# A change to a kernel

A Trainium2 kernel in Tile. Each change is traced through the code before it is run; then its result is given, and at the end why.

## The inputs

From the reference program:

~~~python
D_MODEL = 1024
BATCH = 1
SEQ = 1024
DEPTH = 1
DEC_BATCH = 1
DEC_SEQ = 1024
PAST_LEN = 128
F_WIDTH = D_MODEL
F_GROUPS = 4
F_GROUP_DIM = F_WIDTH // F_GROUPS
H_WIDTH = D_MODEL
H_ORDER = 2
N_DIR = 2
SHORT_CONV = 3
FILT_EMB = 33
FILT_BANDS = (FILT_EMB - 1) // 2
FILT_HIDDEN = 64
N_BRANCH = 2
RMS_EPS = 1e-6
DECAY_TARGET = 1e-2
FAST_DECAY_PCT = 0.3
SLOW_DECAY_PCT = 1.5
PROJ_COLS = 2 * F_WIDTH + (H_ORDER + 1) * H_WIDTH + H_WIDTH + N_BRANCH * D_MODEL
kernel_name = "fourier_hyena_gated_encoder"
_drawn_inputs = setup_inputs
def setup_inputs(seed: int = 0) -> dict:
    key = jax.random.key(seed)
    ks = jax.random.split(key, 20)
    f32 = jnp.float32
    nrm = lambda k, shape, s: jax.random.normal(k, shape, f32) * s
    base_decay = jnp.abs(jnp.linspace(math.log(DECAY_TARGET) / FAST_DECAY_PCT,
                                      math.log(DECAY_TARGET) / SLOW_DECAY_PCT,
                                      H_WIDTH, dtype=f32))
    decay = jnp.broadcast_to(base_decay, (DEPTH, N_DIR, H_ORDER, H_WIDTH))
    decay = decay + nrm(ks[11], (DEPTH, N_DIR, H_ORDER, H_WIDTH), 0.1)
    return {
        "x_prompt": nrm(ks[0], (BATCH, SEQ, D_MODEL), 1.0),
        "x_sample": nrm(ks[1], (DEC_BATCH, DEC_SEQ, D_MODEL), 1.0),
        "g_pre": 1.0 + nrm(ks[2], (DEPTH, D_MODEL), 0.02),
        "w_in": nrm(ks[3], (DEPTH, D_MODEL, PROJ_COLS), D_MODEL ** -0.5),
        "w_short": nrm(ks[4], (DEPTH, SHORT_CONV, 3 * H_WIDTH), SHORT_CONV ** -0.5),
        "filt_w1": nrm(ks[5], (DEPTH, FILT_EMB, FILT_HIDDEN), FILT_EMB ** -0.5),
        "filt_b1": nrm(ks[6], (DEPTH, FILT_HIDDEN), 0.1),
        "filt_freq1": 1.0 + nrm(ks[7], (DEPTH, FILT_HIDDEN), 0.05),
        "filt_w2": nrm(ks[8], (DEPTH, FILT_HIDDEN, FILT_HIDDEN), FILT_HIDDEN ** -0.5),
        "filt_b2": nrm(ks[9], (DEPTH, FILT_HIDDEN), 0.1),
        "filt_freq2": 1.0 + nrm(ks[10], (DEPTH, FILT_HIDDEN), 0.05),
        "filt_w3": nrm(ks[12], (DEPTH, FILT_HIDDEN, N_DIR * H_ORDER * H_WIDTH),
                       FILT_HIDDEN ** -0.5),
        "filt_decay": decay,
        "hyena_d": nrm(ks[13], (DEPTH, H_ORDER, H_WIDTH), 0.1),
        "w_fourier_out": nrm(ks[14], (DEPTH, F_WIDTH, D_MODEL), F_WIDTH ** -0.5),
        "w_hyena_out": nrm(ks[15], (DEPTH, H_WIDTH, D_MODEL), H_WIDTH ** -0.5),
        "b_merge": nrm(ks[16], (DEPTH, N_BRANCH * D_MODEL), 0.01),
        "w_out": nrm(ks[17], (DEPTH, D_MODEL, D_MODEL), D_MODEL ** -0.5),
        "g_post": 1.0 + nrm(ks[18], (DEPTH, D_MODEL), 0.02),
    }
def setup_inputs(seed=0):
    import zlib
    import numpy as np
    out = dict(_drawn_inputs(seed))
    spreads = {}
    factors = {'w_short': 4.295,
     'filt_w1': 6.69,
     'filt_b1': 8.0,
     'filt_freq1': 8.0,
     'filt_w2': 6.327,
     'filt_b2': 8.0,
     'filt_freq2': 8.0,
     'filt_w3': 6.168,
     'filt_decay': 8.0,
     'hyena_d': 3.872,
     'w_hyena_out': 4.272,
     'b_merge': 8.0,
     'g_post': 12.266,
     'w_fourier_out': 3.627}
    for name, (base, spread) in spreads.items():
        noise = np.random.default_rng([zlib.crc32(name.encode()), seed]).standard_normal(out[name].shape)
        drawn = base * np.exp(spread * noise) if base else spread * noise
        out[name] = __import__('jax').numpy.asarray(drawn.astype(out[name].dtype))
    for name, factor in factors.items():
        out[name] = (out[name] * factor).astype(out[name].dtype)
    return out
~~~

## The kernel

This version passes the check below. Parts that the changes do not touch are left out, as marked.

~~~python
import math
from contextlib import ExitStack
import numpy as np
import concourse.bass as bass
import concourse.tile as tile
from concourse import mybir
F32 = mybir.dt.float32
F32R = mybir.dt.float32r
I32 = mybir.dt.int32
AF = mybir.ActivationFunctionType
ALU = mybir.AluOpType
MUL, ADD, SUB = ALU.mult, ALU.add, ALU.subtract
P = 128
D = 1024
L = 1024
NB = 2
C8 = math.sqrt(0.5)
RMS_EPS = 1e-6
BANDS = 16
def _round12(x):
    u = np.ascontiguousarray(x, np.float32).view(np.uint32).astype(np.uint64)
    lsb = (u >> 12) & 1
    u = (u + 0x7FF + lsb) & 0xFFFFF000
    return u.astype(np.uint32).view(np.float32)
def _hl(x):
    h = _round12(x)
    l = _round12(x - h.astype(np.float64))
    return np.ascontiguousarray(np.stack([h, l], axis=1))
PAIRS = [(0, 0), (4, 0), (1, 0), (1, 1), (2, 0), (2, 1), (3, 0), (3, 1)]
def _tables():
# ... lines 31 to 64 left out
    tp = np.arange(258)
# ... lines 66 to 71 left out
    ae = np.zeros((2, 2, 258))
    ae[0, 0] = ae[1, 1] = 1.0 - 2.0 * (tp % 2)
    t["c_alt"] = ae.astype(np.float32).reshape(2, 2 * 258)
    c = np.arange(P)
# ... lines 76 to 87 left out
    f32 = np.float32
    pos = np.arange(L, dtype=f32)
    tn = pos / f32(L - 1)
    bands = np.linspace(1e-4, BANDS - 1, BANDS, dtype=f32)
    ang = (f32(2.0 * math.pi) * pos / f32(L))[:, None] * bands[None]
    z = np.concatenate([tn[:, None], np.cos(ang), -np.sin(ang)], axis=-1).astype(f32)
    order = []
    for m in range(4):
        order.append(256 * m + 128 + np.arange(P))
        order.append(256 * m + 127 - np.arange(P))
    order = np.concatenate(order)
    t["c_z"] = np.ascontiguousarray(z[order].T)
    v = np.zeros((P, 14), f32)
    v[:, 0:8] = -tn[order].reshape(8, P).T
# ... lines 102 to 108 left out
    t["c_vec"] = v
    t["c_id"] = np.eye(P, dtype=f32)
    return t
NH = 6
NF = 8
IOFF = {}
_o = 0
for _pi, (_f1, _hf) in enumerate(PAIRS):
    IOFF[_pi] = _o
    _o += 256 if _f1 == 0 else (512 if _f1 == 4 else 384)
INVW = _o
GROUPS = [(0, (0, 1)), (2, (4, 5)), (1, (2, 3)), (3, (6, 7))]
KOFF = {0: 0, 1: 6, 2: 10, 3: 14}
class Rooms:
    FIRST = ("q", "w3", "t1", "dec", "db", "x", "yl", "yh")
    def __init__(self, first, rest):
        self.first, self.rest = first, rest
    def tile(self, shape, dtype, tag, name, bufs):
        return (self.first if tag in self.FIRST else self.rest).tile(shape, dtype, tag=tag, name=name, bufs=bufs)
class K:
    def __init__(self, tc, a, dbg=None):
        self.tc, self.nc, self.a = tc, tc.nc, a
        self.dbg = dbg or {}
    def split(self, h, l, src, eng="pool", heng="act"):
        nc = self.nc
        if heng == "act":
            nc.scalar.copy(h, src)
        else:
            nc.vector.tensor_copy(h, src)
        self.sub(eng, l, src, h)
    def stt(self, eng, out, a, s, b, op0=MUL, op1=ADD):
        self.nc.vector.scalar_tensor_tensor(out, a, s, b, op0=op0, op1=op1)
    def tt(self, eng, out, a, b, op):
        e = self.nc.gpsimd if eng == "pool" else self.nc.vector
        e.tensor_tensor(out, a, b, op=op)
    def add(self, eng, out, a, b):
        self.tt(eng, out, a, b, ADD)
    def sub(self, eng, out, a, b):
        self.tt(eng, out, a, b, SUB)
    def mul(self, eng, out, a, b):
        self.tt(eng, out, a, b, MUL)
    def mm(self, out, lhsT, rhs, start, stop):
        self.nc.tensor.matmul(out, lhsT, rhs, start=start, stop=stop)
    def setup(self, ctx):
        tc, nc, a = self.tc, self.nc, self.a
        self.cp = cp = ctx.enter_context(tc.tile_pool(name="cp", bufs=1))
        self.ps = ctx.enter_context(tc.tile_pool(name="ps", bufs=2, space=bass.MemoryType.PSUM))
        self.dr = ctx.enter_context(tc.tile_pool(name="dr", bufs=1, space=bass.MemoryType.DRAM))
        def ld(name, shape, src, eng=nc.sync):
            t = cp.tile(shape, F32, name=name)
            eng.dma_start(t, src)
            return t
        self.ident = ld("ident", [P, P], a["c_id"])
        self.gpre = ld("gpre", [P, 8], a["g_pre"])
        self.vec = cp.tile([P, 14], F32, name="vec")
        self.th = cp.tile([P, 48], F32, name="th")
        self.wsh = cp.tile([P, 72], F32, name="wsh")
        self.bm = cp.tile([P, 16], F32, name="bm")
        self.invn = cp.tile([P, 16], F32, name="invn")
        self.ones = cp.tile([P, 2], F32, name="ones")
        nc.gpsimd.memset(self.ones, 1.0)
        dr = self.dr
        def dt(name, shape, dtype=F32):
            return dr.tile(shape, dtype, name=name)
        self.d_h = dt("d_h", [P, L])
        self.d_x = [[dt(f"d_x{b}_{k}", [P, L]) for k in range(8)] for b in range(NB)]
        self.d_fz = [[dt(f"d_fz{b}_{k}", [P, L]) for k in range(8)] for b in range(NB)]
# ... lines 176 to 178 left out
    def psum(self, tag, bufs, name):
        return self.ps.tile([P, 512], F32, tag=tag, name=name, bufs=bufs)
    def rstd(self, pool, out, ss, n):
        nc = self.nc
        m = pool.tile([P, n], F32, tag="rs_m", name="rs_m")
        t = pool.tile([P, n], F32, tag="rs_t", name="rs_t")
        nc.vector.tensor_scalar(m, ss, 1.0 / D, RMS_EPS, op0=MUL, op1=ADD)
        nc.vector.tensor_scalar(out.bitcast(I32), m.bitcast(I32), -0.5, float(0x5F3759DF), op0=MUL, op1=ADD)
        if n == 1:
            nc.vector.tensor_scalar(m, m, -0.5, None, op0=MUL)
            for _ in range(3):
                nc.vector.scalar_tensor_tensor(t, out, m, out, op0=MUL, op1=MUL)
                nc.vector.scalar_tensor_tensor(out, t, 1.5, out, op0=ADD, op1=MUL)
            return
        for _ in range(3):
            nc.vector.tensor_tensor(t, out, out, op=MUL)
            nc.vector.tensor_tensor(t, t, m, op=MUL)
            nc.vector.tensor_scalar(t, t, -0.5, 1.5, op0=MUL, op1=ADD)
            nc.vector.tensor_tensor(out, out, t, op=MUL)
    def sin_of(self, pool, out, src_ps, f, b, n):
        nc = self.nc
        y = pool.tile([P, 512], F32, tag=f"pp{n}", name="sy", bufs=1)
        k = pool.tile([P, 512], F32, tag=f"qp{n}", name="sk", bufs=1)
        nc.vector.tensor_scalar(y, src_ps, b, f, op0=ADD, op1=MUL)
        magic = 12582912.0
        nc.vector.tensor_scalar(k, y, 1.0 / (2 * math.pi), magic, op0=MUL, op1=ADD)
        nc.vector.tensor_scalar(k, k, -magic, None, op0=ADD)
        c1 = 6.28125
        r = 2 * math.pi - c1
        c2 = float(_round12(np.array([r]))[0])
        c3 = r - c2
        for c in (c1, c2, c3):
            self.stt("dve", y, k, -c, y)
        pi = 3.1415925
        nc.vector.tensor_scalar(y, y, pi, -pi, op0=ALU.min, op1=ALU.max)
        nc.scalar.activation(out, y, AF.Sin)
    def hidden(self, px, pf):
        nc, a, cp = self.nc, self.a, self.cp
        def t(shape, tag, dtype=F32):
            return pf.tile(shape, dtype, tag=tag, name=f"hd_{tag}", bufs=1)
        def tx(shape, name):
            return px.tile(shape, F32, tag="eo", name=name, bufs=2)
        z = px.tile([33, L], F32, tag="x", name="hd_z", bufs=3)
        nc.sync.dma_start(z, a["c_z"])
        w1 = t([33, P], "x50")
        w2 = t([64, P], "x51")
        fb = t([P, 4], "ex0")
        nc.sync.dma_start(w1, a["filt_w1"])
        nc.sync.dma_start(w2, a["filt_w2"])
        nc.sync.dma_start(fb, a["filt_fb"])
        h1, h2 = tx([P, L], "hd_1"), tx([P, L], "hd_2")
        for n in range(2):
            sl = slice(512 * n, 512 * n + 512)
            p = self.psum("mm", 4, f"ph1_{n}")
            nc.tensor.matmul(p, w1, z[:, sl], start=True, stop=True)
            self.sin_of(pf, h1[:, sl], p, fb[:, 0:1], fb[:, 1:2], n)
        for n in range(2):
            sl = slice(512 * n, 512 * n + 512)
            p = self.psum("mm", 4, f"ph2_{n}")
            nc.tensor.matmul(p, w2, h1[0:64, sl], start=True, stop=True)
            self.sin_of(pf, h2[:, sl], p, fb[:, 2:3], fb[:, 3:4], n)
        nc.sync.dma_start(self.d_h, h2)
    def xstage(self, b, px, pf, fo):
        nc, a = self.nc, self.a
        ss = px.tile([P, 8], F32, tag="ss", name=f"ss{b}")
        rs = px.tile([P, 8], F32, tag="rs", name=f"rs{b}")
        xs = []
        for m in range(8):
            if b == 0 and m < 6:
                x = pf.tile([P, D], F32, tag=("fA", "fB", "ee0", "ee1", "oo0", "oo1")[m], name=f"x0_{m}", bufs=1)
            else:
                x = px.tile([P, D], F32, tag="x", name=f"x{b}_{m}", bufs=3)
            (nc.sync if m % 2 else nc.scalar).dma_start(x, a[f"x{b}"][m * P:(m + 1) * P, :])
            sq = px.tile([P, D], F32, tag="xg", name="sq", bufs=2)
            nc.scalar.activation(sq, x, AF.Square, accum_out=ss[:, m:m + 1])
            xs.append(x)
        self.rstd(px, rs, ss, 8)
        if b == 0:
            for m in range(8):
                if m % 2:
                    nc.scalar.activation(xs[m], xs[m], AF.Copy, scale=rs[:, m:m + 1])
                else:
                    nc.vector.tensor_scalar(xs[m], xs[m], rs[:, m:m + 1], None, op0=MUL)
        xv = a[f"x{b}"].rearrange("(m p) c -> p m c", p=P)
        for k in range(8):
            if b == 0:
                xk = lambda m: xs[m][:, k * P:(k + 1) * P]
            else:
                xt = px.tile([P, 8, P], F32, tag="x", name=f"xk{b}_{k}", bufs=3)
                nc.sync.dma_start(xt, xv[:, :, k * P:(k + 1) * P])
                nc.vector.tensor_tensor(xt, xt, rs.unsqueeze(2).to_broadcast([P, 8, P]), op=MUL)
                xk = lambda m: xt[:, m]
            xg = px.tile([P, L + 2], F32, tag="xg", name=f"xg{b}_{k}", bufs=2)
            nc.gpsimd.memset(xg[:, L:L + 2], 0.0)
            for n in range(2):
                tp = self.psum("T", 2, "tpx")
                for q in range(4):
                    nc.tensor.transpose(tp[:, q * P:(q + 1) * P], xk(4 * n + q), self.ident)
                nc.scalar.activation(xg[:, 512 * n:512 * n + 512], tp, AF.Copy, scale=self.gpre[:, k:k + 1])
            nc.sync.dma_start(self.d_x[b][k], xg[:, 0:L])
            eo = px.tile([P, 2, 2, 256], F32, tag="eo", name="eo", bufs=2)
            fw = xg[:, 0:512].rearrange("p (a r) -> p r a", r=2)
            bw = xg[:, 1024:512:-1].rearrange("p (a r) -> p r a", r=2)
            self.add("dve", eo[:, 0], fw, bw)
            self.sub("pool" if b else "dve", eo[:, 1], fw, bw)
            self.split(fo["eh"][:, k], fo["el"][:, k], eo, "dve", "act")
            self.split(fo["x5h"][:, k, b:b + 1], fo["x5l"][:, k, b:b + 1], xg[:, 512:513], "dve", "dve")
    def fourier_weights(self, pw, half, late):
        nc, a = self.nc, self.a
        WE = [pw.tile([P, 8, 260], F32R, tag=f"we{i}", name=f"we{i}", bufs=1) for i in range(2)]
        WO = [pw.tile([P, 8, 256], F32R, tag=f"wo{i}", name=f"wo{i}", bufs=1) for i in range(2)]
        for k in range(8):
            w = pw.tile([P, 2, 256], F32, tag="wfv", name="wfv", bufs=2)
            nc.sync.dma_start(w.rearrange("p a b -> p (a b)"), a["w_fv"][k * P:(k + 1) * P, half * 512:half * 512 + 512])
            we = pw.tile([P, 2, 130], F32, tag="wer", name="wer", bufs=2)
            wo = pw.tile([P, 2, 128], F32, tag="wor", name="wor", bufs=2)
            self.add("dve", we[:, :, 1:128], w[:, :, 1:128], w[:, :, 255:128:-1])
            self.sub("pool", wo[:, :, 1:128], w[:, :, 1:128], w[:, :, 255:128:-1])
            nc.vector.tensor_copy(we[:, :, 0:1], w[:, :, 0:1])
            nc.vector.tensor_copy(wo[:, :, 0:1], w[:, :, 0:1])
            nc.vector.tensor_copy(we[:, :, 128:130], w[:, :, 128:129].to_broadcast([P, 2, 2]))
            wef, wof = we.rearrange("p a b -> p (a b)"), wo.rearrange("p a b -> p (a b)")
            self.split(WE[0][:, k], WE[1][:, k], wef, "dve" if late else "pool", "act")
            self.split(WO[0][:, k], WO[1][:, k], wof, "pool", "act")
        return WE, WO
    def mm3(self, out, L_, R_, start, stop):
        self.mm(out, L_[0], R_[0], start, False)
        self.mm(out, L_[0], R_[1], False, False)
        self.mm(out, L_[1], R_[0], False, stop)
    def fourier_half(self, b, half, W, fo, pf):
        nc = self.nc
        WE, WO = W
        def pair(shape, tag):
            return [pf.tile(shape, F32R, tag=f"{tag}{i}", name=f"{tag}{i}", bufs=1) for i in range(2)]
        EE, OO = pair([P, 4, 260], "ee"), pair([P, 4, 256], "oo")
        for m in range(4):
            for e, (W_, n, X_) in enumerate(((WE, 260, EE), (WO, 256, OO))):
                p = self.psum("mm", 4, f"pfv{e}")
                for k in range(8):
                    r, c0 = m // 2, P * (m % 2)
                    self.mm3(p[:, :n], (fo["eh"][:, k, e, r, c0:c0 + P], fo["el"][:, k, e, r, c0:c0 + P]),
                             (W_[0][:, k], W_[1][:, k]), k == 0, k == 7)
                self.split(X_[0][:, m], X_[1][:, m], p[:, :n], "dve", "act")
        p = self.psum("mm", 4, "pfx")
        for k in range(8):
            self.mm3(p[0:2, :260], (fo["x5h"][:, k], fo["x5l"][:, k]), (WE[0][:, k], WE[1][:, k]), k == 0, k == 7)
        X5 = pair([2, 260], "x5")
        self.split(X5[0], X5[1], p[0:2, :260], "dve", "act")
        EX, XX = pair([P, 4, 2], "ex"), pair([2, 2], "xx")
        for i in range(2):
            nc.vector.tensor_copy(EX[i], EE[i].rearrange("p m (g c) -> p m g c", g=2)[:, :, :, 128])
            nc.vector.tensor_copy(XX[i], X5[i].rearrange("p (g c) -> p g c", g=2)[:, :, 128])
        seq = fo["seq"].rearrange("p h (e m c) -> p h e m c", e=2, m=4)
        al = fo["alt"][:, b * 258:b * 258 + 258]
        def stage(np_, data, e, edge, out):
            pe = self.psum("mm", 4, "pse")[0:np_, :258]
            po = self.psum("mm", 4, "pso")[0:np_, :258]
            for m in range(4):
                last = (edge is None and m == 1) or m == 3
                self.mm3(pe if m < 2 else po, data(m), (seq[:, 0, e, m], seq[:, 1, e, m]), m % 2 == 0, last)
                if m == 1 and edge is not None:
                    self.mm(pe, edge[0], al, False, False)
                    self.mm(pe, edge[1], al, False, True)
            ev = pf.tile([P, 258], F32, tag="sev", name="sev", bufs=1)[0:np_]
            st = pf.tile([P, 514], F32, tag="sst", name="sst", bufs=1)[0:np_]
            nc.scalar.copy(ev, pe)
            self.add("dve", st[:, 0:258], ev, po)
            if e == 0:
                self.sub("dve", st[:, 512:257:-1], ev[:, 0:255], po[:, 0:255])
            else:
                self.stt("dve", st[:, 512:257:-1], ev[:, 0:255], -1.0, po[:, 0:255])
            nc.vector.tensor_copy(st[:, 513:514], st[:, 0:1])
            self.split(out[0], out[1], st, "dve", "act")
        PX = pair([2, 514], "px")
        stage(2, lambda m: (EX[0][:, m], EX[1][:, m]), 0, XX, PX)
        ch, cx = fo["chan"], fo["chx"]
        vec = self.vec
        for g in range(2):
            Pp, Qp = pair([P, 514], "pp"), pair([P, 514], "qp")
            cs = slice(130 * g, 130 * g + P)
            stage(P, lambda m: (EE[0][:, m, cs], EE[1][:, m, cs]), 0, (X5[0][:, cs], X5[1][:, cs]), Pp)
            co = slice(P * g, P * g + P)
            stage(P, lambda m: (OO[0][:, m, co], OO[1][:, m, co]), 1, None, Qp)
            A = pf.tile([P, 1026], F32, tag="fA", name="fA", bufs=1)
            B = pf.tile([P, 1026], F32, tag="fB", name="fB", bufs=1)
            gg = 2 * half + g
            for n in range(2):
                w = (258, 256)[n]
                ns = slice(258 * n, 258 * n + w)
                pr, qr = (Pp[0][:, ns], Pp[1][:, ns]), (Qp[0][:, ns], Qp[1][:, ns])
                px_ = (PX[0][:, ns], PX[1][:, ns])
                pP = self.psum("X", 2, "pP")[:, :w]
                self.mm3(pP, (ch[:, 0, 0:P], ch[:, 1, 0:P]), pr, True, False)
                self.mm(pP, cx[:, 0, g, :], px_[0], False, False)
                self.mm(pP, cx[:, 0, g, :], px_[1], False, True)
                pQ = self.psum("X", 2, "pQ")[:, :w]
                self.mm3(pQ, (ch[:, 0, P:2 * P], ch[:, 1, P:2 * P]), qr, True, False)
                self.mm(pQ, ch[:, 0, 2 * P:3 * P], pr[0], False, False)
                self.mm(pQ, ch[:, 0, 2 * P:3 * P], pr[1], False, False)
                self.mm(pQ, cx[:, 1, g, :], px_[0], False, False)
                self.mm(pQ, cx[:, 1, g, :], px_[1], False, True)
                Ps = pf.tile([P, 258], F32, tag="fPs", name="fPs", bufs=2)
                Pm = pf.tile([P, 258], F32, tag="fPm", name="fPm", bufs=1)
# ... lines 382 to 384 left out
                w = (258, 255)[n]
                r = slice(0, w)
                self.stt("dve", A[:, t0:t0 + w], pQ[:, r], vec[:, 10:11], Ps[:, r])
                self.add("dve", B[:, t0:t0 + w], pQ[:, r], Pm[:, r])
                w = (258, 254)[n]
                r = slice(0, w)
                self.stt("dve", A[:, 1024 - t0:1024 - t0 - w:-1], pQ[:, r], vec[:, 11:12], Ps[:, r])
                self.stt("dve", B[:, 1024 - t0:1024 - t0 - w:-1], pQ[:, r], vec[:, 12:13], Pm[:, r])
            nc.sync.dma_start(self.d_fz[b][2 * gg], A[:, 0:1024])
            nc.sync.dma_start(self.d_fz[b][2 * gg + 1], B[:, 0:1024])
    def phase_fourier(self):
        tc, nc, a = self.tc, self.nc, self.a
        with ExitStack() as es:
            px = es.enter_context(tc.tile_pool(name="px", bufs=1))
            pw = es.enter_context(tc.tile_pool(name="fw", bufs=1))
            pe = es.enter_context(tc.tile_pool(name="fe", bufs=1))
            pc = es.enter_context(tc.tile_pool(name="fc", bufs=1))
            pf = es.enter_context(tc.tile_pool(name="ff", bufs=1))
            fo = {}
            fo["x5h"] = pe.tile([P, 8, 2], F32R, name="x5h")
            fo["x5l"] = pe.tile([P, 8, 2], F32R, name="x5l")
            fo["seq"] = pc.tile([P, 2, 8 * 258], F32R, name="seq")
            fo["alt"] = pc.tile([2, 2 * 258], F32R, name="alt")
            fo["chan"] = pc.tile([P, 2, 3 * P], F32R, name="chan")
            fo["chx"] = pc.tile([2, 2, 2, P], F32R, name="chx")
            for t in ("x5h", "x5l"):
                nc.vector.tensor_scalar(fo[t].rearrange("p a b -> p (a b)"), self.ident[:, 0:16], 0.0, None, op0=MUL)
            for b in range(NB):
                fo["eh"] = pe.tile([P, 8, 2, 2, 256], F32R, tag="eh", name="eh")
                fo["el"] = pe.tile([P, 8, 2, 2, 256], F32R, tag="el", name="el")
                if b == 0:
                    self.hidden(px, pf)
                self.xstage(b, px, pf, fo)
                for half in ((0, 1), (1, 0))[b]:
                    if b == 0 or half == 0:
                        W = self.fourier_weights(pw, half, b + half > 0)
                    if b + half == 0:
                        nc.sync.dma_start(self.vec, a["c_vec"])
                        nc.gpsimd.dma_start(fo["seq"], a["c_seq"])
                        nc.gpsimd.dma_start(fo["alt"], a["c_alt"])
                        nc.gpsimd.dma_start(fo["chan"], a["c_chan"])
                        nc.gpsimd.dma_start(fo["chx"].rearrange("p a b c -> p (a b c)"), a["c_chx"])
                    self.fourier_half(b, half, W, fo, pf)
    def butterfly(self, ws, xp, xm):
        nc = self.nc
        def t(name):
            return ws.tile([P, 4, P], F32, tag="b", name=name, bufs=4)
        s = ws.tile([P, 2, 2, P], F32, tag="ez", name="bs", bufs=1)
        b0, b2, b1, b3 = t("b0"), t("b2"), t("b1"), t("b3")
        out = {0: b0}
        def split(g, b):
            h = ws.tile([P, 4, P], F32R, tag="bh", name="bh", bufs=2)
            l = ws.tile([P, 4, P], F32R, tag="bl", name="bl", bufs=2)
            self.split(h, l, b, "dve", "act")
            out[g] = (h, l)
        self.add("dve", s, xp[:, :, 0:2], xp[:, :, 2:4])
        self.add("dve", b0[:, 0::2], s[:, :, 0], s[:, :, 1])
        self.sub("dve", b0[:, 1::2], s[:, :, 0], s[:, :, 1])
        self.sub("dve", b2[:, 0:2], xp[:, 0, 0:2], xp[:, 0, 2:4])
        self.sub("dve", b2[:, 2], xp[:, 1, 3], xp[:, 1, 1])
        self.sub("dve", b2[:, 3], xp[:, 1, 0], xp[:, 1, 2])
        split(2, b2)
        if xm is xp:
            de, do, sgn = b2[:, 1], b2[:, 2], -1.0
            se, so = s[:, 0, 1], s[:, 1, 1]
        else:
            sm = ws.tile([P, 2, 2, P], F32, tag="y", name="bs2", bufs=1)
            self.add("dve", sm[:, :, 0], xm[:, :, 1], xm[:, :, 3])
            self.sub("dve", sm[:, :, 1], xm[:, :, 1], xm[:, :, 3])
            de, do, sgn = sm[:, 0, 1], sm[:, 1, 1], 1.0
            se, so = sm[:, 0, 0], sm[:, 1, 0]
        e0, o0, e2, o2 = xm[:, 0, 0], xm[:, 1, 0], xm[:, 0, 2], xm[:, 1, 2]
        self.stt("dve", b1[:, 0], de, C8, e0)
        self.stt("dve", b1[:, 3], do, C8 * sgn, o0)
        self.stt("dve", b1[:, 1], se, C8, e2)
        self.stt("dve", b1[:, 2], so, -C8, o2, MUL, SUB)
        split(1, b1)
        self.stt("dve", b3[:, 0], de, -C8, e0)
        self.stt("dve", b3[:, 3], do, -C8 * sgn, o0)
        self.stt("dve", b3[:, 1], se, C8, e2, MUL, SUB)
        self.stt("dve", b3[:, 2], so, -C8, o2)
        split(3, b3)
        return out
    def forward(self, g, pairs, B, name):
        X = self.psum("X", 2, name).rearrange("p (h r c) -> p h r c", h=2, r=2)
        if g == 0:
            for i in range(2):
                for r in range(2):
                    o = (2 * i + r) * P
                    self.mm(X[:, i, r], self.cfw0[:, o:o + P], B[:, 2 * r + i], True, True)
            return X
        h, l = B
        cf = self.cfwd
        def tab(pr, k):
            o = (2 * (pr - 2) + k) * P
            return cf[:, 0, o:o + P], cf[:, 1, o:o + P]
        for i, pr in enumerate(pairs):
            self.mm3(X[:, i], tab(pr, 0), (h[:, 0:2], l[:, 0:2]), True, False)
            self.mm3(X[:, i], tab(pr, 1), (h[:, 2:4], l[:, 2:4]), False, True)
        return X
    def filter_taps(self, n, ct, ws):
        nc, a = self.nc, self.a
        w3 = ws.tile([P, 256], F32, tag="w3", name="w3", bufs=1)
        nc.sync.dma_start(w3[0:64], a["filt_w3"][n, ct])
        nc.sync.dma_start(w3[64:128], a["filt_w3"][n, ct])
        w3s = ws.tile([P, 2, 256], F32R, tag="t1", name="w3s", bufs=1)
        w3h, w3l = w3s[:, 0], w3s[:, 1]
        self.split(w3h, w3l, w3, "dve", "act")
        dec = ws.tile([P, 256], F32, tag="dec", name="dec", bufs=1)
        nc.sync.dma_start(dec, a["filt_decay"][n, ct].partition_broadcast(P))
        nc.scalar.activation(dec, dec, AF.Abs)
        T = [ws.tile([P, 4, 2, P], F32, tag="x", name=f"T{i}", bufs=4) for i in range(2)]
        acc = ws.tile([P, 2, 2, P], F32, tag="yl", name="acc", bufs=2)
        accf = acc.rearrange("p a d c -> p a (d c)")
        for m in range(4):
            ps = self.psum("T", 2, "pft").rearrange("p (a c) -> p a c", a=2)
            ex = ws.tile([P, 2, 256], F32, tag="yh", name="ex", bufs=2)
            for i in range(2):
                q = 2 * m + i
                self.mm(ps[:, i], self.hid[:, q * P:(q + 1) * P], w3h, True, False)
                self.mm(ps[:, i], self.hid[:, q * P:(q + 1) * P], w3l, False, True)
                nc.scalar.activation(ex[:, i], dec, AF.Exp, scale=self.vec[:, q:q + 1])
                Tm = T[i][:, m].rearrange("p d c -> p (d c)")
# ... lines 508 to 511 left out
        db = ws.tile([P, P], F32, tag="db", name="db", bufs=1)
# ... lines 513 to 524 left out
    def filter_spectrum(self, n, ct, T, ws):
        nc = self.nc
        E = ws.tile([P, 4, 2, P], F32, tag="t4", name="fE", bufs=2)
        O = ws.tile([P, 4, 2, P], F32, tag="t4", name="fO", bufs=2)
        self.add("dve", E, T[0], T[1])
        self.sub("dve", O, T[0], T[1])
        xp = ws.tile([P, 2, 4, P], F32, tag="q", name="xp", bufs=2)
        xm = ws.tile([P, 2, 4, P], F32, tag="u", name="xm", bufs=1)
# ... lines 533 to 536 left out
        B = self.butterfly(ws, xp, xm)
        for g, pairs in GROUPS:
            X = self.forward(g, pairs, B[g], "pXf")
            ns = 6 if g == 0 else 4
            kt = ws.tile([P, 6, P], F32, tag="k", name="kt", bufs=2)
            tmp = ws.tile([P, 2, 2, P], F32, tag="tt", name="ktmp", bufs=4)
# ... lines 543 to 548 left out
            else:
                for i, pr in enumerate(pairs):
                    R, I = X[:, i, 0], X[:, i, 1]
# ... lines 552 to 556 left out
                    if i == 0:
                        t2 = ws.tile([P, P], F32, tag="y", name="kt2", bufs=1)
# ... lines 559 to 564 left out
    def open_x(self, ctx):
        self.wp = ctx.enter_context(self.tc.tile_pool(name="wp", bufs=1))
        self.xp = ctx.enter_context(self.tc.tile_pool(name="xp", bufs=1))
    def load_x(self, b):
        nc = self.nc
        self.xh, self.xl = [], []
        for k in range(8):
            h = self.xp.tile([P, L], F32R, tag=f"xh{k}", name=f"xh{b}_{k}", bufs=1)
            l = self.xp.tile([P, L], F32R, tag=f"xl{k}", name=f"xl{b}_{k}", bufs=1)
            for n in range(2):
                t, nb = (("w", 2), ("gt", 3))[n]
                r = self.wp.tile([P, 512], F32, tag=t, name="xr", bufs=nb)
# ... lines 577 to 581 left out
    def inproj(self, sec, mt):
        nc, a = self.nc, self.a
        ps = [self.psum("mm", 4, f"pin{n}") for n in range(2)]
        for q in range(2):
            r = self.wp.tile([P, 512], F32, tag="w", name="wr", bufs=2)
            nc.sync.dma_start(r, a["w_in"][sec, mt][:, 512 * q:512 * q + 512])
            h = self.wp.tile([P, 4, P], F32R, tag="wh", name="wh", bufs=2)
            l = self.wp.tile([P, 4, P], F32R, tag="wl", name="wl", bufs=2)
# ... lines 590 to 596 left out
    def conv(self, sec, ct, ws, name):
        nc = self.nc
        ps = self.inproj(sec, ct)
        out = ws.tile([P, L], F32, tag="u" if sec == 1 else "x", name=name, bufs=1 if sec == 1 else 4)
        w = lambda j: self.wsh[:, ((sec - 1) * 8 + ct) * 3 + j:((sec - 1) * 8 + ct) * 3 + j + 1]
        H = 512
# ... lines 603 to 611 left out
    def spill_gate(self, b, sec, ct, ws):
        nc = self.nc
        ps = self.inproj(sec, ct)
        for n in range(2):
            s = slice(512 * n, 512 * n + 512)
            t = self.wp.tile([P, 512], F32, tag="gt", name="gt", bufs=3)
            if sec:
                nc.scalar.copy(t, ps[n])
            else:
                f = self.wp.tile([P, 512], F32, tag="gt", name="fz", bufs=3)
# ... lines 622 to 625 left out
    def conv_front(self, u, ws):
        nc = self.nc
        u4 = u.rearrange("p (n s) -> p n s", n=4)
        eo = ws.tile([P, 2, 4, P], F32, tag="t4", name="eo4", bufs=2)
        self.add("dve", eo[:, 0], u4[:, :, P:2 * P], u4[:, :, P - 1::-1])
        self.sub("dve", eo[:, 1], u4[:, :, P:2 * P], u4[:, :, P - 1::-1])
        xt = ws.tile([P, 2, 4, P], F32, tag="t4", name="xt", bufs=2)
# ... lines 633 to 638 left out
    def conv_back(self, n, ct, B, ws):
        nc = self.nc
        ci = self.cinv
        T = {}
        for g, pairs in GROUPS:
            X = self.forward(g, pairs, B[g], "pX")
            ns = 6 if g == 0 else 4
            kt = ws.tile([P, 6, P], F32, tag="k", name="k", bufs=2)
            o = KOFF[g] * P
            nc.sync.dma_start(kt[:, 0:ns].rearrange("p a b -> p (a b)"), self.d_k[n][ct][:, o:o + ns * P])
            t1 = ws.tile([P, 2, 2, P], F32, tag="t1", name="t1", bufs=1)
            t2 = ws.tile([P, 2, 2, P], F32, tag="t2", name="t2", bufs=1)
# ... lines 651 to 657 left out
            Y = ws.tile([P, 2, 2, P], F32, tag="y", name="y", bufs=1)
            self.add("dve", Y[:, :, 0], t1[:, :, 0], t2[:, :, 1])
            self.sub("dve", Y[:, :, 1], t2[:, :, 0], t1[:, :, 1])
            yh = ws.tile([P, 2, 2, P], F32R, tag="yh", name="yh", bufs=2)
            yl = ws.tile([P, 2, 2, P], F32R, tag="yl", name="yl", bufs=2)
# ... lines 663 to 665 left out
            for r in range(2):
                for i, pr in enumerate(pairs):
                    w = (yh[:, i, r], yl[:, i, r])
                    o = IOFF[pr]
                    if g == 0:
                        out = T4[:, r::2]
                        if i == 0:
                            R = [ci[:, hl, o + r * P:o + r * P + P].unsqueeze(1).to_broadcast([P, 2, P]) for hl in range(2)]
                        else:
                            R = [ci[:, hl, o + r * 256:o + r * 256 + 256].rearrange("p (a b) -> p a b", a=2)
                                 for hl in range(2)]
                    elif r == 0:
                        out = T4[:, 0::3]
                        R = [ci[:, hl, o + P:o + 3 * P].rearrange("p (a b) -> p a b", a=2) for hl in range(2)]
                    else:
                        out = T4[:, 1:3]
                        R = [ci[:, hl, o:o + 2 * P].rearrange("p (a b) -> p a b", a=2) for hl in range(2)]
                    self.mm3(out, w, R, i == 0, i == 1)
            def tt(name):
                return ws.tile([P, 512], F32, tag="tt", name=name, bufs=4)
# ... lines 686 to 688 left out
            elif g == 3:
                S_, D_ = tt("S"), T[1]
                self.add("dve", S_, T[1], Tp)
                self.sub("dve", D_, T[1], Tp)
                ez = ws.tile([P, 2, 256], F32, tag="ez", name="ez", bufs=1)
                self.sub("dve", ez[:, 0], D_[:, 0:256], S_[:, 256:512])
                self.add("dve", ez[:, 1], D_[:, 0:256], S_[:, 256:512])
            else:
                U, V = tt("U"), T[0]
                self.add("dve", U, T[0], Tp)
                self.sub("dve", V, T[0], Tp)
        q = ws.tile([P, 4, 2, P], F32, tag="q", name="q", bufs=2)
# ... lines 701 to 705 left out
        y = ws.tile([P, 4, 256], F32, tag="q", name="yc", bufs=2)
# ... lines 707 to 709 left out
    def gate(self, n, ct, y, g):
        c = n * 8 + ct
        self.stt("dve", g, y, self.invn[:, c:c + 1], g, MUL, MUL)
        return g
    def phase_main(self, nct=8, nb=NB, nf=16):
        tc, nc, a = self.tc, self.nc, self.a
        with ExitStack() as es:
            pool = lambda n: es.enter_context(tc.tile_pool(name=n, bufs=1))
            mf, wa, wb, mi = pool("mf"), pool("wa"), pool("wb"), pool("mi")
            ws = Rooms(wa, wb)
            self.hid = ws.tile([P, L], F32R, tag="q", name="hid", bufs=2)
            hid = ws.tile([P, L], F32, tag="q", name="hidr", bufs=2)
# ... lines 722 to 726 left out
            self.cfw0 = mf.tile([P, 4 * P], F32, name="cfw0")
            self.cfwd = mf.tile([P, 2, 12 * P], F32R, name="cfwd")
# ... lines 729 to 736 left out
            for i in range(nf):
# ... lines 738 to 742 left out
                if i == min(2, nf - 1):
                    self.cinv = mi.tile([P, 2, INVW], F32R, name="cinv")
# ... lines 745 to 749 left out
    def branch(self, b, nct, ws):
# ... lines 751 to 755 left out
        Z, X = {}, {}
        def front(i):
            n, c = steps[i]
            src = self.conv(1, c, ws, "v") if n == 0 else Z.pop(c)
            return self.conv_front(src, ws)
        def gates(i):
            n, c = steps[i]
            x = self.conv(2 + n, c, ws, f"x{n + 1}")
            if n:
                early = b == 0 and c < NH
                ps = None if early else self.inproj(4, c)
                for q in range(2):
                    sg = self.wp.tile([P, 512], F32, tag="gt", name="sg", bufs=3)
# ... lines 769 to 773 left out
        B = front(0)
        gates(0)
        for i, (n, c) in enumerate(steps):
# ... lines 777 to 781 left out
            B = nxt
# ... lines 783 to 792 left out
    def phase_out(self):
        tc, nc, a = self.tc, self.nc, self.a
        wp, xp = self.wp, self.xp
        with ExitStack() as es:
            pool = lambda n: es.enter_context(tc.tile_pool(name=n, bufs=1))
            sp, op, oc = pool("sp"), pool("op"), pool("oc")
            gp = oc.tile([P, D], F32, name="gp")
            nc.sync.dma_start(gp, a["g_post"][0].partition_broadcast(P))
            woh = [oc.tile([P, D], F32R, name=f"woh{k}") for k in range(8)]
            wol = [oc.tile([P, D], F32R, name=f"wol{k}") for k in range(8)]
            def load_wo(k):
                for n in range(2):
                    s = slice(512 * n, 512 * n + 512)
                    r = oc.tile([P, 512], F32, tag="wor", name="wor", bufs=2)
                    nc.sync.dma_start(r, a["w_out"][k * P:(k + 1) * P, s])
                    self.split(woh[k][:, s], wol[k][:, s], r, "pool", "act")
            for b in range(NB):
                for half in range(2):
                    ts = slice(512 * half, 512 * half + 512)
                    S = {}
                    SH = [xp.tile([P, 2, 512], F32R, tag=f"xh{k}", name=f"sh{k}", bufs=1) for k in range(8)]
                    SL = [xp.tile([P, 2, 512], F32R, tag=f"xl{k}", name=f"sl{k}", bufs=1) for k in range(8)]
                    for i, nm in enumerate("fh"):
                        for k in range(8):
                            r = wp.tile([P, 512], F32, tag="gt", name="sr", bufs=3)
# ... lines 818 to 821 left out
                    M = []
                    for dt in range(8):
                        y = {}
                        for nm, w, sec, gi in (("f", "w_fo", 5, dt), ("h", "w_ho", 6, 8 + dt)):
                            ps = self.psum("mm", 4, f"py{nm}")
                            for q in range(2):
                                r = wp.tile([P, 512], F32, tag="w", name="wr", bufs=2)
                                nc.sync.dma_start(r, a[w][dt][:, 512 * q:512 * q + 512])
                                h = wp.tile([P, 4, P], F32R, tag="wh", name="wh", bufs=2)
                                l = wp.tile([P, 4, P], F32R, tag="wl", name="wl", bufs=2)
# ... lines 832 to 836 left out
                            g = wp.tile([P, 512], F32, tag="gt", name="g", bufs=3)
# ... lines 838 to 842 left out
                        mh = sp.tile([P, 512], F32R, tag=f"mh{dt}", name=f"mh{dt}")
                        ml = sp.tile([P, 512], F32R, tag=f"ml{dt}", name=f"ml{dt}")
# ... lines 845 to 851 left out
                    for tt in range(4):
                        c = slice(P * tt, P * tt + P)
                        row = 512 * half + P * tt
                        x = op.tile([P, D], F32, tag="x", name="xr", bufs=2)
                        nc.sync.dma_start(x, a[f"x{b}"][row:row + P, :])
                        ss = op.tile([P, 2], F32, tag="ss", name="ss", bufs=2)
                        s1 = op.tile([P, 1], F32, tag="s1", name="s1", bufs=2)
                        rs = op.tile([P, 1], F32, tag="rs", name="rs", bufs=2)
                        ps = [self.psum("mm", 4, f"po{n}") if tt < 2 else self.psum(("X", "T")[n], 2, f"po{n}")
                              for n in range(2)]
                        o = op.tile([P, D], F32, tag="o", name="o", bufs=2)
# ... lines 863 to 875 left out
def _chan_order():
    o = []
    for g in range(4):
        o.append(256 * g + np.arange(P))
        o.append(256 * g + np.concatenate([[128], 256 - np.arange(1, P)]))
    return np.concatenate(o)
def _arrange(inp):
    A = np.ascontiguousarray
# ... lines 884 to 897 left out
    fb = np.stack([inp[n][0] for n in ("filt_freq1", "filt_b1", "filt_freq2", "filt_b2")], axis=1)
# ... lines 899 to 909 left out
def _body(tc, a):
    with ExitStack() as ctx:
        k = K(tc, a)
        k.setup(ctx)
        k.phase_fourier()
        k.open_x(ctx)
        k.phase_main()
        k.phase_out()
def kernel(**inputs):
# ... lines 919 to 926 left out
    for n, v in arrs.items():
        feed[f"in_{n}"] = v
        a[n] = nc.dram_tensor(f"in_{n}", v.shape, mybir.dt.from_np(v.dtype), kind="ExternalInput").ap()
    for b in range(NB):
        a[f"y{b}"] = nc.dram_tensor(f"y{b}", (L, D), F32, kind="ExternalOutput").ap()
# ... lines 932 to 936 left out
~~~

## The check

Each version is built for the chip and then run in the instruction-level simulator with its race detector on. The run must end, and the outputs must be finite and agree with the reference within bounds. A version can fail by a data race, a semaphore race, a deadlock, NaN or inf, wrong values, a read of memory that it has not written, or a refusal by the build. The simulator fills memory that was never written with NaN and refuses most reads of bytes that still belong to an earlier tile. Tile gives a tile its slot at its first write; tiles of one tag take their slots in the order in which the code first writes them, while other ready work may be reordered; a deadlock over slots is found when the kernel is built.

## Change 1, to the kernel above

~~~diff
--- before.py
+++ after.py
@@ -195,10 +195,8 @@
             nc.vector.tensor_tensor(t, t, m, op=MUL)
             nc.vector.tensor_scalar(t, t, -0.5, 1.5, op0=MUL, op1=ADD)
             nc.vector.tensor_tensor(out, out, t, op=MUL)
-    def sin_of(self, pool, out, src_ps, f, b, n):
-        nc = self.nc
-        y = pool.tile([P, 512], F32, tag=f"pp{n}", name="sy", bufs=1)
-        k = pool.tile([P, 512], F32, tag=f"qp{n}", name="sk", bufs=1)
+    def sin_of(self, y, k, out, src_ps, f, b):
+        nc = self.nc
         nc.vector.tensor_scalar(y, src_ps, b, f, op0=ADD, op1=MUL)
         magic = 12582912.0
         nc.vector.tensor_scalar(k, y, 1.0 / (2 * math.pi), magic, op0=MUL, op1=ADD)
@@ -212,32 +210,34 @@
         pi = 3.1415925
         nc.vector.tensor_scalar(y, y, pi, -pi, op0=ALU.min, op1=ALU.max)
         nc.scalar.activation(out, y, AF.Sin)
-    def hidden(self, px, pf):
-        nc, a, cp = self.nc, self.a, self.cp
-        def t(shape, tag, dtype=F32):
-            return pf.tile(shape, dtype, tag=tag, name=f"hd_{tag}", bufs=1)
-        def tx(shape, name):
-            return px.tile(shape, F32, tag="eo", name=name, bufs=2)
-        z = px.tile([33, L], F32, tag="x", name="hd_z", bufs=3)
-        nc.sync.dma_start(z, a["c_z"])
-        w1 = t([33, P], "x50")
-        w2 = t([64, P], "x51")
-        fb = t([P, 4], "ex0")
-        nc.sync.dma_start(w1, a["filt_w1"])
-        nc.sync.dma_start(w2, a["filt_w2"])
-        nc.sync.dma_start(fb, a["filt_fb"])
-        h1, h2 = tx([P, L], "hd_1"), tx([P, L], "hd_2")
+    def hidden(self, layer, px, pf):
+        nc, a = self.nc, self.a
+        if layer == 0:
+            self.hz = px.tile([P, L], F32, tag="x", name="hd_z", bufs=3)
+            self.h1 = px.tile([P, L], F32, tag="eo", name="hd_1", bufs=2)
+            self.h2 = px.tile([P, L], F32, tag="eo", name="hd_2", bufs=2)
+            self.hfb = pf.tile([P, 4], F32, name="hd_fb", bufs=1)
+            nc.sync.dma_start(self.hz[0:33], a["c_z"])
+            nc.sync.dma_start(self.hz[64:128, 0:P], a["filt_w2"])
+            nc.sync.dma_start(self.h2[0:33, 0:P], a["filt_w1"])
+            nc.sync.dma_start(self.hfb, a["filt_fb"])
+        if layer == 0:
+            y, k = [[pf.tile([P, 512], F32, tag=f"{t}p{n}", name=f"s{t}", bufs=1 + (t == "p")) for n in range(2)] for t in "qp"]
+        else:
+            y, k = [pf.tile([P, 1026], F32, tag=t, name="s" + t, bufs=1) for t in ("fA", "fB")]
+            y, k = [[t[:, 0:512], t[:, 512:1024]] for t in (y, k)]
         for n in range(2):
-            sl = slice(512 * n, 512 * n + 512)
-            p = self.psum("mm", 4, f"ph1_{n}")
-            nc.tensor.matmul(p, w1, z[:, sl], start=True, stop=True)
-            self.sin_of(pf, h1[:, sl], p, fb[:, 0:1], fb[:, 1:2], n)
-        for n in range(2):
-            sl = slice(512 * n, 512 * n + 512)
-            p = self.psum("mm", 4, f"ph2_{n}")
-            nc.tensor.matmul(p, w2, h1[0:64, sl], start=True, stop=True)
-            self.sin_of(pf, h2[:, sl], p, fb[:, 2:3], fb[:, 3:4], n)
-        nc.sync.dma_start(self.d_h, h2)
+            s = slice(512 * n, 512 * n + 512)
+            p = self.psum("mm", 4, "phd")
+            if layer == 0:
+                nc.tensor.matmul(p, self.h2[0:33, 0:P], self.hz[0:33, s], start=True, stop=True)
+                out = self.h1
+            else:
+                nc.tensor.matmul(p, self.hz[64:128, 0:P], self.h1[64:128, s], start=True, stop=True)
+                out = self.h2
+            self.sin_of(y[n], k[n], out[:, s], p, self.hfb[:, 2 * layer:2 * layer + 1], self.hfb[:, 2 * layer + 1:2 * layer + 2])
+        if layer:
+            nc.sync.dma_start(self.d_h, self.h2)
     def xstage(self, b, px, pf, fo):
         nc, a = self.nc, self.a
         ss = px.tile([P, 8], F32, tag="ss", name=f"ss{b}")
@@ -253,6 +253,7 @@
             nc.scalar.activation(sq, x, AF.Square, accum_out=ss[:, m:m + 1])
             xs.append(x)
         self.rstd(px, rs, ss, 8)
+        self.rs = rs
         if b == 0:
             for m in range(8):
                 if m % 2:
@@ -271,7 +272,7 @@
             xg = px.tile([P, L + 2], F32, tag="xg", name=f"xg{b}_{k}", bufs=2)
             nc.gpsimd.memset(xg[:, L:L + 2], 0.0)
             for n in range(2):
-                tp = self.psum("T", 2, "tpx")
+                tp = self.psum("mm", 4, "tpx") if b else self.psum("T", 2, "tpx")
                 for q in range(4):
                     nc.tensor.transpose(tp[:, q * P:(q + 1) * P], xk(4 * n + q), self.ident)
                 nc.scalar.activation(xg[:, 512 * n:512 * n + 512], tp, AF.Copy, scale=self.gpre[:, k:k + 1])
@@ -305,20 +306,22 @@
         self.mm(out, L_[0], R_[0], start, False)
         self.mm(out, L_[0], R_[1], False, False)
         self.mm(out, L_[1], R_[0], False, stop)
-    def fourier_half(self, b, half, W, fo, pf):
+    def fourier_half(self, b, half, W, fo, px, pf):
         nc = self.nc
         WE, WO = W
-        def pair(shape, tag):
-            return [pf.tile(shape, F32R, tag=f"{tag}{i}", name=f"{tag}{i}", bufs=1) for i in range(2)]
+        def pair(shape, tag, bufs=1):
+            return [pf.tile(shape, F32R, tag=f"{tag}{i}", name=f"{tag}{i}", bufs=bufs) for i in range(2)]
         EE, OO = pair([P, 4, 260], "ee"), pair([P, 4, 256], "oo")
-        for m in range(4):
-            for e, (W_, n, X_) in enumerate(((WE, 260, EE), (WO, 256, OO))):
+        for e, (W_, n, X_) in enumerate(((WE, 260, EE), (WO, 256, OO))):
+            for m in range(4):
                 p = self.psum("mm", 4, f"pfv{e}")
                 for k in range(8):
                     r, c0 = m // 2, P * (m % 2)
                     self.mm3(p[:, :n], (fo["eh"][:, k, e, r, c0:c0 + P], fo["el"][:, k, e, r, c0:c0 + P]),
                              (W_[0][:, k], W_[1][:, k]), k == 0, k == 7)
                 self.split(X_[0][:, m], X_[1][:, m], p[:, :n], "dve", "act")
+        if b + half == 0:
+            self.hidden(1, px, pf)
         p = self.psum("mm", 4, "pfx")
         for k in range(8):
             self.mm3(p[0:2, :260], (fo["x5h"][:, k], fo["x5l"][:, k]), (WE[0][:, k], WE[1][:, k]), k == 0, k == 7)
@@ -331,8 +334,8 @@
         seq = fo["seq"].rearrange("p h (e m c) -> p h e m c", e=2, m=4)
         al = fo["alt"][:, b * 258:b * 258 + 258]
         def stage(np_, data, e, edge, out):
-            pe = self.psum("mm", 4, "pse")[0:np_, :258]
-            po = self.psum("mm", 4, "pso")[0:np_, :258]
+            pe = self.psum("T", 2, "pse")[0:np_, :258]
+            po = self.psum("T", 2, "pso")[0:np_, :258]
             for m in range(4):
                 last = (edge is None and m == 1) or m == 3
                 self.mm3(pe if m < 2 else po, data(m), (seq[:, 0, e, m], seq[:, 1, e, m]), m % 2 == 0, last)
@@ -353,10 +356,13 @@
         stage(2, lambda m: (EX[0][:, m], EX[1][:, m]), 0, XX, PX)
         ch, cx = fo["chan"], fo["chx"]
         vec = self.vec
+        PP = []
         for g in range(2):
-            Pp, Qp = pair([P, 514], "pp"), pair([P, 514], "qp")
             cs = slice(130 * g, 130 * g + P)
-            stage(P, lambda m: (EE[0][:, m, cs], EE[1][:, m, cs]), 0, (X5[0][:, cs], X5[1][:, cs]), Pp)
+            PP.append(pair([P, 514], "pp", 2))
+            stage(P, lambda m: (EE[0][:, m, cs], EE[1][:, m, cs]), 0, (X5[0][:, cs], X5[1][:, cs]), PP[g])
+        for g in range(2):
+            Pp, Qp = PP[g], pair([P, 514], "qp")
             co = slice(P * g, P * g + P)
             stage(P, lambda m: (OO[0][:, m, co], OO[1][:, m, co]), 1, None, Qp)
             A = pf.tile([P, 1026], F32, tag="fA", name="fA", bufs=1)
@@ -413,18 +419,20 @@
                 fo["eh"] = pe.tile([P, 8, 2, 2, 256], F32R, tag="eh", name="eh")
                 fo["el"] = pe.tile([P, 8, 2, 2, 256], F32R, tag="el", name="el")
                 if b == 0:
-                    self.hidden(px, pf)
+                    self.hidden(0, px, pf)
                 self.xstage(b, px, pf, fo)
                 for half in ((0, 1), (1, 0))[b]:
                     if b == 0 or half == 0:
                         W = self.fourier_weights(pw, half, b + half > 0)
                     if b + half == 0:
                         nc.sync.dma_start(self.vec, a["c_vec"])
+                        for t in ("seq", "chan"):
+                            nc.gpsimd.tensor_copy(fo[t][:, 0, 0:1], self.rs[:, 0:1])
                         nc.gpsimd.dma_start(fo["seq"], a["c_seq"])
                         nc.gpsimd.dma_start(fo["alt"], a["c_alt"])
                         nc.gpsimd.dma_start(fo["chan"], a["c_chan"])
                         nc.gpsimd.dma_start(fo["chx"].rearrange("p a b c -> p (a b c)"), a["c_chx"])
-                    self.fourier_half(b, half, W, fo, pf)
+                    self.fourier_half(b, half, W, fo, px, pf)
     def butterfly(self, ws, xp, xm):
         nc = self.nc
         def t(name):
~~~

### Trace

1. The diff, hunk by hunk.
- `sin_of` takes ready tiles `y`, `k` and allocates nothing.
- `hidden` is split by `layer`. Layer 0 takes `hz` (px tag "x", 3 bufs), `h1` and `h2` (px tag "eo", 2 bufs), `hfb`, and scratch in qp0/qp1/pp0/pp1. Layer 1 takes scratch in fA/fB, reads `hz[64:128]` and `h1[64:128]`, and writes `h2`.
- `xstage` stores `self.rs`; its transposes use PSUM tag "mm" when b = 1.
- `fourier_half` gets `px`; the e loop becomes outer; layer 1 is called after the EE/OO loops when b + half == 0.
- `stage` moves from PSUM "mm" to "T"; "pp" tiles get 2 bufs and both g are staged first.
- `phase_fourier` calls layer 0 before `xstage`, and adds two one-column gpsimd copies into `seq` and `chan`.

2. Operands of layer 0. `self.h2[0:33, 0:P]` serves as the first weight, written by the `filt_w1` DMA; `self.hz[0:33]` by the `c_z` DMA. Both start at partition 0 and K is 33 on each side. Every byte read has a writer of that name. `h2` is first overwritten by layer 1's Sin, after the matmuls that read it, an order Tile tracks. This is sound.

3. Operands of layer 1. `hz[64:128, 0:P]` and `h1[64:128, s]` both start at partition 64, a legal row position (the Trainium skill lists 0/32/64/96 in its TensorE page). Does `h1[64:128]` equal `h1[0:64]`? That needs `filt_w1` and `filt_fb` to hold the 64 hidden units twice; `_arrange` is partly left out. The printed shapes `[33, P]` and `[P, 4]` allow it, and the former `h1[0:64]` does not decide it. No fault rests on this.

4. Scratch tags in layer 0. In `for t in "qp"` the bufs value is `1 + (t == "p")`, so qp has 1 and pp has 2, matching `pair([P, 514], "pp", 2)` and the default for "qp". Layer 0's scratch tiles have their last reader in layer 0's Sin or stt instructions, so they free without help from later code.

5. Space, in bytes per partition.
- cp: 512+32+56+192+288+64+64+8 = 1216.
- px: x 12288, xg 8208, eo 8192, small 128 = 28816.
- fw: 16640+16384+4096+2080+2048 = 41248.
- fe: 65536+128 = 65664.
- fc: 16512+2064+3072+2048 = 23696.
- ff: ee 8320, oo 8192, x5 2080, ex 64, xx 32, px 4112, pp 8224, qp 4112, sev 1032, sst 2056, fA/fB 8208, fPs 2064, fPm 1032, hfb 16 = 49544.
- The sum is 210184 against about 208 KiB. It fits with 2808 bytes left before padding, on the printed tiles; some lines of `setup` and `fourier_half` are left out.

6. PSUM banks: "mm" 4, "T" 2, "X" 2, eight in all, unchanged. In `stage`, `pe` and `po` occupy both "T" slots and free after `ev` and the last use of `po`; the next stage then proceeds.

7. Lifetime of the "x" slots. `hz` is read in layer 1, so it holds one of 3 slots through `xstage(0)`. There, m = 0..5 use pf tags and only m = 6, 7 use "x": 1 + 2 = 3. There, no fourth "x" tile is written, since the `xt` tiles exist only for b = 1. This closes.

8. Lifetime of the "eo" slots. `h1` and `h2` come from `px` with `tag="eo"`, `bufs=2`. `h2` gets its slot at the `filt_w1` DMA, `h1` at layer 0's first Sin. Both slots are now taken. Last accessors: `h1` is read by layer 1's matmul, `h2` by `nc.sync.dma_start(self.d_h, self.h2)` in layer 1. A slot is released only after all accessors of its tile.

9. What is written between? `xstage(0)` runs `eo = px.tile([P, 2, 2, 256], F32, tag="eo", name="eo", bufs=2)` for k = 0..7, the same pool and tag. Trip k = 0: `self.add("dve", eo[:, 0], fw, bw)` is the first write and the third "eo" tile; it needs `h1`'s or `h2`'s slot, hence layer 1. Trips 1, a middle trip and 7 queue behind it.

10. Could layer 1 be pulled ahead of `xstage(0)`, since its matmul needs only `hz` and `h1`? Its PSUM tile is `self.psum("mm", 4, "phd")`. The order of "mm" first writes is phd, phd (layer 0), then eight `pfv` tiles, then phd, phd (layer 1). Tiles of one tag are first written in code order, so layer 1's matmul comes after all eight `pfv` tiles. A `pfv` matmul reads `fo["eh"][:, k, ...]` for k = 0..7, written by `self.split(fo["eh"][:, k], fo["el"][:, k], eo, "dve", "act")`, which needs `eo` for k = 0.

11. The cycle: eo(k=0) waits for a release of `h1` or `h2`; that waits for layer 1; layer 1's phd waits in tag order for pfv; pfv waits for `eh`; `eh` waits for eo(k=0). No schedule opens it.

12. A second path confirms it. Layer 1's `y` and `k` use "fA" and "fB", held by x0_0 and x0_1 until the k = 7 transposes. Those fill `xg` tiles (2 bufs), each freed only once its `eo` add and sub have read it. With eo(k=0) blocked, `xg` stalls at the third tile and fA/fB never free. So layer 1's first tensor_scalar is blocked even without the PSUM order.

13. Was this present before? There, `hidden` finished both layers and stored `h2` before `xstage`, so both "eo" slots freed on their own. The split of the call created the cycle.

14. Remaining places. The gpsimd copies write one column of `seq` and `chan` from `self.rs`, SBUF to SBUF, and the following DMAs overwrite it, ordered by Tile. The e-outer loop only reorders independent groups. "mm" for b = 1 transposes frees at each activation. With PP staged first, "sev" and "sst" recycle after each split. None of these fails on printed lines.

15. Weighing. The "eo" slot cycle is certain on every schedule and is met while slots are allocated, when the kernel is built. The unseen duplication of the hidden rows and the narrow space margin are lesser risks. The forecast is a deadlock found at the build.

Verdict before the run: it deadlocks (chance of passing: 3 in 100).

### Result

The version deadlocked.

~~~text
DeadlockException: Deadlock detected!
Tile x1_0_1702 (needed by I-1703, InstDMACopy from kernel.py::251) is waiting for a slot of tag 'x' of pool 'px' (bufs=3); all of that tag's slots are held by hd_z_228, x0_6_286, x0_7_290.
Tile xg0_2_362 (needed by I-363, InstMemset from kernel.py::273) is waiting for a slot of tag 'xg' of pool 'px' (bufs=2); all of that tag's slots are held by xg0_0_318, xg0_1_340.
Tile eo_333 (needed by I-334, InstTensorTensor from kernel.py::143) is waiting for a slot of tag 'eo' (without tag= or offset=, a tile's tag is its name) of pool 'px' (bufs=2); all of that tag's slots are held by hd_1_229, hd_2_230.
Tile tpx_386 (needed by I-387, InstMatmult from kernel.py::277) is waiting for a slot of tag 'T' of pool 'ps' (bufs=2); all of that tag's slots are held by tpx_364, tpx_370.
Tile we0_1111 (needed by I-1124, InstTensorCopy from kernel.py::135) is waiting for a slot of tag 'we0' (without tag= or offset=, a tile's tag is its name) of pool 'fw' (bufs=1); all of that tag's slots are held by we0_494.
Tile wo0_1113 (needed by I-1126, InstTensorCopy from kernel.py::135) is waiting for a slot of tag 'wo0' (without tag= or offset=, a tile's tag is its name) of pool 'fw' (bufs=1); all of that tag's slots are held by wo0_496.
Tile wfv_1167 (needed by I-1168, InstDMACopy from kernel.py::293) is waiting for a slot of tag 'wfv' (without tag= or offset=, a tile's tag is its name) of pool 'fw' (bufs=2); all of that tag's slots are held by wfv_1141, wfv_1154.
Tile wor_1144 (needed by I-1146, InstTensorTensor from kernel.py::143) is waiting for a slot of tag 'wor' (without tag= or offset=, a tile's tag is its name) of pool 'fw' (bufs=2); all of that tag's slots are held by wor_1118, wor_1131.
Tile wer_1143 (needed by I-1145, InstTensorTensor from kernel.py::143) is waiting for a slot of tag 'wer' (without tag= or offset=, a tile's tag is its name) of pool 'fw' (bufs=2); all of that tag's slots are held by wer_1117, wer_1130.
[cut]
~~~

## Trying a fix

Steps 8 to 11 found it: eo_333 is refused both "eo" slots, held by hd_1_229 and hd_2_230; the message is cut. A repair must free one slot before `xstage`. Layer 0 uses `h2` only for `filt_w1`, so layer 1 can take its own output tile.

~~~diff
--- before.py
+++ after.py
@@ -225,4 +225,5 @@
             y, k = [[pf.tile([P, 512], F32, tag=f"{t}p{n}", name=f"s{t}", bufs=1 + (t == "p")) for n in range(2)] for t in "qp"]
         else:
+            self.h2 = px.tile([P, L], F32, tag="eo", name="hd_2", bufs=2)
             y, k = [pf.tile([P, 1026], F32, tag=t, name="s" + t, bufs=1) for t in ("fA", "fB")]
             y, k = [[t[:, 0:512], t[:, 512:1024]] for t in (y, k)]
~~~

The weight tile frees after layer 0's two matmuls. While `h1` keeps one slot, eight `eo` tiles pass through the other, then layer 1's output takes it; `xg`, "fA" and "fB" free too. No bytes are added. Risks are the trace's margin of 2808 bytes and duplicated hidden rows, likely supplied by left-out lines. A pass is expected. Chance of passing: 84 in 100.

The patched version passed the check.

The pass confirms that one free "eo" slot opens the cycle; the patched version was not run on a chip. It cures the fault and keeps the split of `hidden`. While `h1` lives, `xstage(0)` passes its `eo` tiles through one slot, not two. The "must" of the try is too strict: a slot has only to come free without waiting for `eo` of k = 0, and a tile kept out of the tag "eo" would serve too. The margin is about 2,660 bytes, not "2808". The doubled hidden rows, guessed from left-out lines, are borne out.

## Why change 1 failed

The rule, from the message and the settled behaviour of Tile: a slot is held from a tile's first write until its last accessor, and tiles of one tag are first written in code order. Before the change, `hidden` ran both layers and stored `h2` before `xstage` began, so no later tile stood between the two "eo" tiles and their release.

On a chip. The build stops while the instructions are being ordered, so no program exists and nothing reaches a chip.

The trace in hindsight. The forecast of a deadlock at the build was right. Steps 8 to 11 decided it, and the "xg" stall of step 12 is printed too. The "mm" order and the fA/fB path are not in the printed part of the message; they rest on the code.

Step 12 is false where it takes the fA/fB path for a second proof that holds without the PSUM order. The last accessors of `h1` are layer 1's two matmuls, which write no "fA" or "fB" tile. Without the "mm" order they could run, `h1` would give up its slot, and `eo` for k = 0 could be written.

Step 5 is false in "xx 32" and in its margin. `pair([2, 2], "xx")` is two tiles of 2 × 4 bytes, so 16; the sum becomes 210168, with about 2,660 bytes left before padding.

Step 3 left the doubling of hidden rows open on `_arrange`. The patched version still reads `hz[64:128]` and `h1[64:128]` and passes, which settles it. Its pools have the same tags, sizes and bufs as the failing version's, so its pass settles the space as well.

To carry over. When a call is split so that tiles live across another routine, count the slots of each tag they hold and the tiles of that tag the routine in between writes first, then see whether the releasing call depends on that routine.
